# A change to a kernel

A Trainium2 kernel in Tile. Each change is traced through the code before it is run; then its result is given, and at the end why.

## The inputs

From the reference program:

~~~python
D_MODEL = 1024
BATCH = 1
SEQ = 512
DEPTH = 1
HEAD_DIM = 64
A_HEADS = 8
B_HEADS = 8
IDX_HEADS = 8
IDX_DIM = 64
DILATED_PATTERNS = ((128, 1), (512, 4), (2048, 16))
TOPK_MAX = 256
D_A = A_HEADS * HEAD_DIM
D_B = B_HEADS * HEAD_DIM
D_FF = ((8 * D_MODEL + 767) // 768) * 256
ROPE_THETA = 10000.0
RMS_EPS = 1e-6
BLOCK = 128
ATTN_SCALE = HEAD_DIM ** -0.5
IDX_SCALE = (IDX_DIM ** -0.5) * (IDX_HEADS ** -0.5)
IN_SPLITS = (D_A, D_A, D_A, D_B, HEAD_DIM, HEAD_DIM, IDX_HEADS * IDX_DIM, IDX_DIM, IDX_HEADS, D_MODEL, D_MODEL)
IN_OFFSETS = tuple(int(o) for o in np.cumsum(IN_SPLITS)[:-1])
D_IN = int(sum(IN_SPLITS))
kernel_name = 'hybrid_dilated_dsa_gated_block'
_drawn_inputs = setup_inputs
def setup_inputs(seed: int = 0) -> dict:
    key = jax.random.key(seed)
    ks = jax.random.split(key, 12)
    f32 = jnp.float32
    def dense(k, shape, fan_in):
        return jax.random.normal(k, shape, f32) * fan_in ** -0.5
    def gain(k, shape):
        return 1.0 + 0.02 * jax.random.normal(k, shape, f32)
    return {
        'x': jax.random.normal(ks[0], (BATCH, SEQ, D_MODEL), f32),
        'norm_mix': gain(ks[1], (DEPTH, D_MODEL)),
        'w_in': dense(ks[2], (DEPTH, D_MODEL, D_IN), D_MODEL),
        'w_up_a': dense(ks[3], (DEPTH, D_A, D_MODEL), D_A),
        'w_up_b': dense(ks[4], (DEPTH, D_B, D_MODEL), D_B),
        'w_out': dense(ks[5], (DEPTH, D_MODEL, D_MODEL), D_MODEL),
        'norm_ffn': gain(ks[6], (DEPTH, D_MODEL)),
        'w_gate': dense(ks[7], (DEPTH, D_MODEL, D_FF), D_MODEL),
        'w_up': dense(ks[8], (DEPTH, D_MODEL, D_FF), D_MODEL),
        'w_down': dense(ks[9], (DEPTH, D_FF, D_MODEL), D_FF),
        'norm_final': gain(ks[10], (D_MODEL,)),
    }
def setup_inputs(seed=0):
    import zlib
    import numpy as np
    out = dict(_drawn_inputs(seed))
    spreads = {}
    factors = {'norm_mix': 4.492, 'norm_ffn': 3.75, 'norm_final': 2.921}
    for name, (base, spread) in spreads.items():
        noise = np.random.default_rng([zlib.crc32(name.encode()), seed]).standard_normal(out[name].shape)
        drawn = base * np.exp(spread * noise) if base else spread * noise
        out[name] = __import__('jax').numpy.asarray(drawn.astype(out[name].dtype))
    for name, factor in factors.items():
        out[name] = (out[name] * factor).astype(out[name].dtype)
    return out
~~~

## The kernel

This version passes the check below.

~~~python
import math
from contextlib import ExitStack, contextmanager
import numpy as np
import concourse.bass as bass
import concourse.tile as tile
from concourse import mybir
from concourse._compat import with_exitstack
from concourse.masks import make_identity
F32 = mybir.dt.float32
F32R = mybir.dt.float32r
AF = mybir.ActivationFunctionType
ALU = mybir.AluOpType
P = 128
T = 512
D = 1024
KT = D // P
NB = T // P
HD = 64
NH = 8
DFF = 2816
NF = DFF // P
D_IN = 4808
TOPK = 128
EPS = 1e-6
NEG = -1.0e30
LOWEST = -3.0e38
ATTN_SCALE = HD ** -0.5
IDX_SCALE = (64 ** -0.5) * (8 ** -0.5)
QA, KA, VA, QB, KB, VB, QI, KI, WI, GA, GB = (
    0, 512, 1024, 1536, 2048, 2112, 2176, 2688, 2752, 2760, 3784)
@with_exitstack
def hybrid_block(ctx: ExitStack, tc: tile.TileContext, x, norm_mix, w_in, w_up_a, w_up_b, w_out,
                 norm_ffn, w_gate, w_up, w_down, norm_final, c_rope, c_ropeT, c_mask, out):
    nc = tc.nc
    x2 = x.rearrange("b t d -> (b t) d")
    out2 = out.rearrange("b t d -> (b t) d")
    win, wua, wub, wo = w_in[0], w_up_a[0], w_up_b[0], w_out[0]
    wg, wu, wd = w_gate[0], w_up[0], w_down[0]
    const = ctx.enter_context(tc.tile_pool(name="const", bufs=1))
    kp = ctx.enter_context(tc.tile_pool(name="kp", bufs=1))
    small = ctx.enter_context(tc.tile_pool(name="small", bufs=4))
    at_stack = ExitStack()
    wp = ctx.enter_context(tc.tile_pool(name="wp", bufs=1))
    ap = at_stack.enter_context(tc.tile_pool(name="ap", bufs=1))
    levels = {}
    @contextmanager
    def level(n):
        saved = tc.cur_priority
        tc.cur_priority = levels.get(n, 1000000 * n)
        try:
            yield
        finally:
            levels[n] = tc.cur_priority
            tc.cur_priority = saved
    def k2(dt=F32, name="k2"):
        return kp.tile([P, 512], dt, tag="k2", bufs=K2, name=name)
    K2 = 39
    RAW, WB = 5, 8
    NFP = 12
    TKL = 4
    VAB = 3
    LOWB = 1
    PRE = 2
    DV = 0
    LEAD = 8
    GAT = (1, 2, 5)
    UPA = 4
    RES = 4
    NQB = 20
    SW1, SW2 = (0,), (1,)
    SQD = (0, 1)
    WPER = (1, 0, 1)
    NWARM = 12
    W2A = 4
    SPB2 = 2
    PH = (-1,)
    IA, IB, IC = 3, 3, 3
    W2B = 4
    GSX, GSQ = 1, nc.sync
    WB0 = 2
    GTF = 1
    NSB = 2
    SQ = {0: (), 1: (0, 1), 2: (2, 3)}
    GROUPS = ((0,), (1,), (2, 3))
    KLP = 1
    SPA = (3, 3, 2, 1)
    SPB = 3
    TK = (1, 1, 1)
    DVE_T = 99
    MARGIN = 3
    ET = mybir.EngineType
    MENG = {ET.PE, ET.DVE, ET.Activation, ET.Pool}
    RT1, RT2, RT3 = 1, 1, 1
    PLO = [(0, 1)]
    PLOA = (1,)
    YB = 4
    DOTF = 1.0
    ident = const.tile([P, P], F32, name="ident")
    make_identity(nc, ident)
    xs = []
    tc.cur_priority = 1000000
    def load_x(b):
        halves = []
        for h in range(2):
            t = k2(name=f"x_{b}_{h}")
            nc.sync.dma_start(t, x2[b * P:(b + 1) * P, h * 512:(h + 1) * 512])
            halves.append(t)
        return halves
    WMAX = 512
    cnt = [0]
    MAN = [False]
    class Chunk:
        def __init__(self, src, cols, kts=KT, per=2, pool_lo=None):
            self.cols, self.kts, self.per, self.pool_lo = cols, kts, per, pool_lo
            self.n = sum(c for _, c in cols)
            self.sv = src.rearrange("(k p) c -> p k c", p=P)
            self.res, self.pending, self.fetched = [], None, []
        def done(self):
            return len(self.res) == self.kts and self.pending is None
        def view(self, tile_):
            return tile_[:, :self.per * self.n].rearrange("p (a c) -> p a c", a=self.per)
        def fetch(self):
            k0 = len(self.res) + self.per * len(self.fetched)
            raw = self.view(wp.tile([P, WMAX], F32, tag="raw", bufs=RAW, name="raw"))
            o = 0
            for c0, cn in self.cols:
                nc.sync.dma_start(raw[:, :, o:o + cn], self.sv[:, k0:k0 + self.per, c0:c0 + cn])
                o += cn
            self.fetched.append(raw)
        def more(self):
            if self.pending:
                raw, hi, lo = self.pending
                cnt[0] += 1
                who = self.pool_lo or PLO[0]
                eng = nc.gpsimd if who[cnt[0] % len(who)] else nc.vector
                eng.tensor_tensor(lo, raw, hi.bitcast(F32), op=ALU.subtract)
                self.pending = None
                return
            if not self.fetched:
                self.fetch()
            raw = self.fetched.pop(0)
            hi = self.view(wp.tile([P, WMAX], F32R, tag="whi", bufs=WB, name="whi"))
            lo = self.view(wp.tile([P, WMAX], F32R, tag="wlo", bufs=WB, name="wlo"))
            nc.scalar.activation(hi, raw, AF.Copy)
            self.res += [(hi[:, j], lo[:, j]) for j in range(self.per)]
            self.pending = (raw, hi, lo)
        def __getitem__(self, k):
            while k >= len(self.res) or (self.pending and k >= len(self.res) - self.per):
                self.more()
            return self.res[k]
    def chunk(*args, **kw):
        c = Chunk(*args, **kw)
        while not c.done():
            c.more()
        return c
    coming = []
    def ahead():
        while coming and coming[0].done():
            coming.pop(0)
        if coming:
            coming[0].more()
    def stream(*args, **kw):
        c = Chunk(*args, **kw)
        return lambda: c
    def mm3(o, l, r, start, stop):
        nc.tensor.matmul(o, l[0], r[0], start=start, stop=False)
        nc.tensor.matmul(o, l[1], r[0], start=False, stop=False)
        nc.tensor.matmul(o, l[0], r[1], start=False, stop=stop)
    ps = ctx.enter_context(tc.tile_pool(name="ps", bufs=1, space=bass.MemoryType.PSUM))
    def acc(name="acc"):
        return ps.tile([P, 512], F32, tag="acc", bufs=3, name=name)
    def trp(name="tr"):
        return ps.tile([P, 512], F32, tag="tr", bufs=2, name=name)
    def sps(name="s"):
        return ps.tile([P, 512], F32, tag="s", bufs=3, name=name)
    gs = const.tile([16, P], F32, name="gs")
    start = ExitStack()
    start.enter_context(tc.manual_schedule())
    warm = const.tile([P, 1], F32, name="warm")
    nc.scalar.activation(warm, ident[:, 0:1], AF.Sqrt)
    if GSX:
        xs.append(load_x(0))
    GSQ.dma_start(gs[0:8, :], norm_mix.rearrange("o (k p) -> (o k) p", p=P))
    GSQ.dma_start(gs[8:16, :], norm_ffn.rearrange("o (k p) -> (o k) p", p=P))
    if not GSX:
        xs.append(load_x(0))
    W_I1 = Chunk(win, [(QI, 256)], pool_lo=SW1)
    W_I2 = Chunk(win, [(QI + 256, 328)], per=1, pool_lo=SW2)
    for i in range(4):
        W_I1.fetch()
    for b in range(1, NB):
        xs.append(load_x(b))
    W_I2.fetch()
    rope = k2(name="rope").rearrange("p (b s d) -> p b s d", b=NB, s=2)
    nc.sync.dma_start(rope, c_rope)
    ropeT = ap.tile([P, 2, 512], F32, name="ropeT")
    wt = acc("warm")
    for _ in range(NWARM):
        nc.tensor.transpose(wt[:, :P], ident, ident)
    gT = const.tile([P, 16], F32, name="gT")
    def turn_g():
        gp = acc("gp")
        nc.tensor.transpose(gp[:, :16], gs, ident[:16, :16])
        nc.vector.tensor_copy(gT, gp[:, :16])
    if GTF:
        turn_g()
    def rstd_of(v, n, name, r=None, scaled=False):
        q = [small.tile([P, n], F32, tag=f"rstd{i}", name=f"{name}_{i}") for i in range(3)]
        t = small.tile([P, n], F32, tag="rstd_t", name=f"{name}_t")
        nc.scalar.activation(q[0], v, AF.Sqrt)
        nc.vector.reciprocal(q[0], q[0])
        for i, three in ((0, 3.0), (1, 12.0)):
            if n == 1:
                nc.vector.scalar_tensor_tensor(t, q[i], v, q[i], op0=ALU.mult, op1=ALU.mult)
            else:
                nc.vector.tensor_tensor(t, q[i], q[i], op=ALU.mult)
                nc.vector.tensor_tensor(t, t, v, op=ALU.mult)
            nc.vector.scalar_tensor_tensor(q[i + 1], t, three, q[i], op0=ALU.subtract, op1=ALU.mult)
        if scaled:
            return q[2]
        r = const.tile([P, n], F32, name=f"{name}_r") if r is None else r
        nc.vector.tensor_scalar(r, q[2], 0.0625, None, op0=ALU.mult)
        return r
    def mean_sq(s0, s1, n, name):
        v = small.tile([P, n], F32, tag="rstd_v", name=f"{name}_v")
        nc.vector.tensor_scalar(v, s0, 1.0 / D, EPS, op0=ALU.mult, op1=ALU.add)
        nc.vector.scalar_tensor_tensor(v, s1, 1.0 / D, v, op0=ALU.mult, op1=ALU.add)
        return v
    def row_bcast(r, name, alloc, pool=None):
        p_ = alloc("rb")
        for b in range(NB):
            nc.tensor.transpose(p_[:, b * P:(b + 1) * P], r[:, b:b + 1].to_broadcast([P, P]), ident)
        t = pool.tile([P, 512], F32, name=name) if pool else k2(name=name)
        nc.vector.tensor_copy(t, p_)
        return t
    hT = [(k2(F32R, f"hTh{k}"), k2(F32R, f"hTl{k}")) for k in range(KT)]
    rs1 = const.tile([P, NB], F32, name="rs1")
    def turn_x(bs, kk):
        n = len(bs)
        p_ = [alloc("xT") for alloc in ((trp, sps) if kk else (sps, trp))]
        for j in range(4):
            for i, b in enumerate(bs):
                k = kk + j
                nc.tensor.transpose(p_[j % 2][:, (j // 2 * n + i) * P:(j // 2 * n + i + 1) * P],
                                    xs[b][k // 4][:, (k % 4) * P:(k % 4 + 1) * P], ident)
        return p_
    def split_x(p_, bs, kk):
        n = len(bs)
        c = slice(bs[0] * P, (bs[-1] + 1) * P)
        for j in range(4):
            k = kk + j
            hi, lo = hT[k]
            src = p_[j % 2][:, j // 2 * n * P:(j // 2 + 1) * n * P]
            nc.scalar.activation(hi[:, c], src, AF.Copy, scale=gT[:, k:k + 1])
            nc.vector.scalar_tensor_tensor(lo[:, c], src, gT[:, k:k + 1], hi[:, c].bitcast(F32), op0=ALU.mult, op1=ALU.subtract)
            yield
    ssh = const.tile([P, NB, 2], F32, name="ssh")
    def square_x(b):
        for h in range(2):
            jk = ap.tile([P, 512], F32, tag="sm", bufs=4, name="junk")
            if SQD[h]:
                nc.vector.scalar_tensor_tensor(jk, xs[b][h], 1.0, xs[b][h], op0=ALU.mult, op1=ALU.mult, accum_out=ssh[:, b, h:h + 1])
            else:
                nc.scalar.activation(jk, xs[b][h], AF.Square, accum_out=ssh[:, b, h:h + 1])
    queue, later = [], []
    debt = [0.0]
    def defer(n, fn):
        if MAN[0]:
            later.append([n, fn])
        else:
            fn()
    def settle(n=1):
        for _ in range(n):
            for e in later:
                e[0] -= 1
            while any(e[0] <= 0 for e in later):
                i = next(i for i, e in enumerate(later) if e[0] <= 0)
                later.pop(i)[1]()
    def run_part():
        cost, part = queue.pop(0)
        part()
        settle()
        if MAN[0]:
            ahead()
        topk_some(TK[2])
        debt[0] -= cost
    def fill(us):
        debt[0] += us
        with level(3):
            while queue and debt[0] > 0:
                run_part()
        if not queue:
            debt[0] = min(debt[0], 0.0)
    def drain(until=0):
        with level(3):
            while len(queue) > until:
                run_part()
            if not queue:
                settle(9)
        debt[0] = 0.0
    def proj_parts(get_w, n, b, done, alloc=None):
        p_ = []
        def part(k0):
            if k0 == 0:
                p_.append((alloc or acc)("proj"))
            W = get_w()
            for k in range(k0, k0 + 4):
                hi, lo = hT[k]
                mm3(p_[0][:, :n], (hi[:, b * P:(b + 1) * P], lo[:, b * P:(b + 1) * P]), W[k], k == 0, k == KT - 1)
            if k0 + 4 == KT:
                done(p_[0])
        return [(12 * n / 2400, lambda k0=k0: part(k0)) for k0 in (0, 4)]
    def lazily(make):
        got = []
        def get():
            if not got:
                got.append(make())
            return got[0]
        return get
    def rope_to(z, src, nh, b):
        r = rs1[:, b:b + 1]
        s3 = src.rearrange("p (h d) -> p h d", d=HD)
        if nh <= 4:
            t1 = k2(name="t1")
            t1, t2 = t1[:, :nh * HD], t1[:, 256:256 + nh * HD]
        else:
            t1, t2 = k2(name="t1")[:, :nh * HD], k2(name="t2")[:, :nh * HD]
        t13 = t1.rearrange("p (h d) -> p h d", d=HD)
        t23 = t2.rearrange("p (h d) -> p h d", d=HD)
        C = rope[:, b, 0, :].unsqueeze(1).to_broadcast([P, nh, HD])
        Sn = rope[:, b, 1, 0:32].unsqueeze(1).to_broadcast([P, nh, 32])
        Sp = rope[:, b, 1, 32:64].unsqueeze(1).to_broadcast([P, nh, 32])
        nc.vector.scalar_tensor_tensor(t13, s3, r, C, op0=ALU.mult, op1=ALU.mult)
        nc.vector.scalar_tensor_tensor(t23[:, :, 0:32], s3[:, :, 32:64], r, Sn, op0=ALU.mult, op1=ALU.mult)
        nc.vector.scalar_tensor_tensor(t23[:, :, 32:64], s3[:, :, 0:32], r, Sp, op0=ALU.mult, op1=ALU.mult)
        nc.gpsimd.tensor_tensor(z, t1, t2, op=ALU.add)
    HALF = [slice(0, 64), slice(64, 128)]
    HALF = [slice(0, 64), slice(64, 128)]
    def queries(z, name):
        q = [k2(F32R, f"{name}{h}") for h in range(2)]
        for h, r in enumerate(HALF):
            nc.scalar.activation(q[h][r, :], z[r, :], AF.Copy)
        def low():
            for h, r in enumerate(HALF):
                nc.vector.tensor_tensor(q[h][HALF[1 - h], :], z[r, :], q[h][r, :].bitcast(F32), op=ALU.subtract)
        defer(1, low)
        return q
    def key_pair(z, name):
        hi, lo = k2(F32R, name + "h"), k2(F32R, name + "l")
        nc.scalar.activation(hi, z, AF.Copy)
        nc.vector.tensor_tensor(lo, z, hi.bitcast(F32), op=ALU.subtract)
        return (hi, hi), (lo, lo)
    def keys(z, name):
        hi, lo = [[k2(F32R, f"{name}{h}{x}") for h in range(2)] for x in "hl"]
        for h, r in enumerate(HALF):
            nc.scalar.activation(hi[h][r, :], z[r, :], AF.Copy)
            nc.scalar.activation(hi[h][HALF[1 - h], :], z[r, :], AF.Copy)
        def low():
            for h, r in enumerate(HALF):
                (nc.gpsimd if KLP else nc.vector).tensor_tensor(lo[h][r, :], z[r, :], hi[h][r, :].bitcast(F32), op=ALU.subtract)
                nc.scalar.activation(lo[h][HALF[1 - h], :], lo[h][r, :].bitcast(F32), AF.Copy)
        defer(1, low)
        return hi, lo
    def key_twice(z, name):
        hi, lo = k2(F32R, name + "h"), k2(F32R, name + "l")
        r = HALF[0]
        for o in HALF:
            nc.scalar.activation(hi[o, :], z[r, :], AF.Copy)
        def low():
            for o in HALF:
                nc.vector.tensor_tensor(lo[o, :], z[r, :], hi[r, :].bitcast(F32), op=ALU.subtract)
        defer(1, low)
        return (hi, hi), (lo, lo)
    def heads_T(zs, slot, name):
        p_ = acc(name)
        for b in range(NB):
            nc.tensor.transpose(p_[:, b * P:(b + 1) * P], zs[b][:, slot * P:(slot + 1) * P], ident)
        return p_
    def slot_parts(get_w, m, done):
        p_ = []
        def part(k0):
            if k0 == 0:
                p_.append(acc("slot"))
            W = get_w()
            for k in range(k0, k0 + 2):
                mm3(p_[0], (W[k][0][:, m * P:(m + 1) * P], W[k][1][:, m * P:(m + 1) * P]), hT[k], k == 0, k == KT - 1)
            if k0 + 2 == KT:
                done(p_[0])
        return [(6 * 512 / 2400, lambda k0=k0: part(k0)) for k0 in range(0, KT, 2)]
    def rope_T(p_, rows, then):
        raw, sw, z = kp.tile([P, 512], F32, tag="rp", bufs=2, name="raw"), k2(name="sw"), k2(name="z")
        nc.scalar.activation(raw, p_, AF.Copy)
        for i in range(rows // 32):
            o = 32 * (i ^ 1)
            nc.sync.dma_start(sw[32 * i:32 * i + 32, :], raw[o:o + 32, :])
        r = slice(0, rows)
        def straight():
            (nc.vector if RT1 else nc.gpsimd).tensor_tensor(z[r, :], raw[r, :], ropeT[r, 0, :], op=ALU.mult)
        def crossed():
            (nc.vector if RT2 else nc.gpsimd).tensor_tensor(sw[r, :], sw[r, :], ropeT[r, 1, :], op=ALU.mult)
            (nc.vector if RT3 else nc.gpsimd).tensor_tensor(z[r, :], z[r, :], sw[r, :], op=ALU.add)
            defer(1, lambda: then(z))
        defer(1, straight)
        defer(3, crossed)
        return raw
    def idx_parts(res, tiles):
        zs = lazily(lambda: [k2(name=f"z1_{b}") for b in range(2)] + [k2(name=f"z2_{b}") for b in range(NB)])
        z1 = lambda b: zs()[b // 2][:, (b % 2) * 256:(b % 2 + 1) * 256]
        z2 = lambda b: zs()[2 + b][:, :384]
        def done1(p_, b):
            rope_to(z1(b), p_[:, :256], 4, b)
        def done2(p_, b):
            rope_to(z2(b)[:, :320], p_[:, :320], 5, b)
            nc.gpsimd.tensor_copy(z2(b)[:, 320:384], z2(b)[:, 256:320])
            nc.vector.tensor_scalar(tiles[:, b, :], p_[:, 320:328], rs1[:, b:b + 1], IDX_SCALE, op0=ALU.mult, op1=ALU.mult)
        first = [proj_parts(lambda: W_I1, 256, b, lambda p_, b=b: roped.append(lambda: done1(p_, b)), sps if b >= SPB2 else None) for b in range(NB)]
        second = [proj_parts(lambda: W_I2, 328, b, lambda p_, b=b: done2(p_, b)) for b in range(NB)]
        def turn(i, z, slot):
            return [(0.43, lambda: res.__setitem__(i, (queries if i else key_pair)(heads_T([z(b) for b in range(NB)], slot, f"idx{i}"), f"idx{i}")))]
        return (first, second, [turn(1, z1, 0), turn(2, z1, 1)], [turn(0, z2, 2), turn(3, z2, 0), turn(4, z2, 1)])
    def mqa_parts(res):
        ws = [stream(win, [(QB + 256 * c, 256)]) for c in range(2)] + [stream(win, [(KB, 128)], per=4)]
        def done_q(i, p_):
            rope_T(p_, P, lambda z: res.__setitem__(1 + i, queries(z, f"qB{i}")))
        def done_kv(p_):
            kv.append(rope_T(p_, HD, lambda z: res.__setitem__(0, key_twice(z, "kB"))))
        def turn_v():
            t_ = acc("vT")
            for b in range(NB):
                nc.tensor.transpose(t_[:, b * HD:(b + 1) * HD], kv[0][HALF[1], b * P:(b + 1) * P], ident[HALF[1], HALF[1]])
            v = vb()
            for b in range(NB):
                src = t_[:, b * HD:(b + 1) * HD]
                nc.scalar.activation(v[:, b, 0:64], src, AF.Copy, scale=rs1[:, b:b + 1])
                nc.vector.scalar_tensor_tensor(v[:, b, 64:128], src, rs1[:, b:b + 1],
                                               v[:, b, 0:64].bitcast(F32), op0=ALU.mult, op1=ALU.subtract)
        kv = []
        return ([slot_parts(ws[2], 0, done_kv)] +
                [slot_parts(ws[i // 2], i % 2, lambda p_, i=i: done_q(i, p_)) for i in range(4)], [(0.43, turn_v)], ws)
    va = {}
    def va_parts(c):
        get_w = stream(win, [(VA + 256 * c, 256)])
        def done(p_, b):
            for pr in (2 * c, 2 * c + 1):
                if b == 0:
                    va[pr] = ap.tile([P, NB, 2, P], F32R, tag="va", bufs=VAB, name=f"va{pr}")
                src = p_[:, pr % 2 * P:(pr % 2 + 1) * P].rearrange("p (s d) -> p s d", s=2)
                vh, vl = va[pr][:, b, :, 0:64], va[pr][:, b, :, 64:128]
                nc.scalar.activation(vh, src, AF.Copy, scale=rs1[:, b:b + 1])
                defer(1, lambda vl=vl, src=src, vh=vh: nc.vector.scalar_tensor_tensor(
                    vl, src, rs1[:, b:b + 1], vh.bitcast(F32), op0=ALU.mult, op1=ALU.subtract))
        return [proj_parts(get_w, 256, b, lambda p_, b=b: done(p_, b)) for b in range(NB)], get_w
    qkA = {}
    def qka_parts(pr):
        get_w = stream(win, [(QA + P * pr, P), (KA + P * pr, P)])
        qkA[pr] = {}
        def done(m, p_):
            rope_T(p_, P, lambda z: qkA[pr].__setitem__(m, (keys if m else queries)(z, f"qk{m}A{pr}")))
        return [slot_parts(get_w, m, lambda p_, m=m: done(m, p_)) for m in range(2)], get_w
    def gate_parts(base, c, store):
        get_w = stream(win, [(base + c * 256, 256)])
        def part(m, k0, p_):
            if k0 == 0:
                p_.append(acc("gate"))
            W = get_w()
            for k in range(k0, k0 + 2):
                l = (W[k][0][:, m * P:(m + 1) * P], W[k][1][:, m * P:(m + 1) * P])
                mm3(p_[0], l, hT[k], k == 0, k == KT - 1)
            if k0 + 2 == KT:
                t = k2(name="gate")
                nc.vector.tensor_tensor(t, p_[0], rb1[0], op=ALU.mult)
                defer(1, lambda: nc.scalar.activation(t, t, AF.Tanh, scale=0.5))
                store.append(t)
        res = []
        for m in range(2):
            p_ = []
            res.append([(6 * 512 / 2400, lambda m=m, k0=k0, p_=p_: part(m, k0, p_)) for k0 in range(0, KT, 2)])
        return res, get_w
    def flat(*lists):
        return [x for l in lists for x in l]
    def qk(o, q, k, half, b, w):
        qs = slice(b * P, (b + 1) * P)
        return [(o[:, :w], q[half][:, qs], part[half][:, :w]) for part in k]
    def qk_units(units, name):
        tiles = [sps(name) for _ in units]
        mms = [qk(t, q, k, half, b, (b + 1) * P) for t, (q, k, half, b) in zip(tiles, units)]
        for i in range(2):
            for m in mms:
                nc.tensor.matmul(*m[i], start=i == 0, stop=i == 1)
        return tiles
    zero = const.tile([P, P], F32, name="zero")
    nc.gpsimd.memset(zero, 0.0)
    maskb = {0: const.tile([P, P], F32, name="maskb0")}
    nc.gpsimd.affine_select(out=maskb[0], in_=zero, compare_op=ALU.is_ge, fill=NEG, base=0,
                            pattern=[[-1, P]], channel_multiplier=1)
    top, cur = {}, {}
    def topk_ops():
        for r in range(TOPK // 8):
            for b in (3, 2, 1):
                src = score[b] if r == 0 else cur[b]
                yield nc.vector.max(top[b][:, 8 * r:8 * r + 8], src[:, :(b + 1) * P])
            if r < TOPK // 8 - 1:
                for b in (3, 2, 1):
                    w = (b + 1) * P
                    src = score[b] if r == 0 else cur[b]
                    yield nc.vector.match_replace(cur[b][:, :w], top[b][:, 8 * r:8 * r + 8], src[:, :w], LOWEST)
        for b in (3, 2, 1):
            w = (b + 1) * P
            thr = top[b][:, TOPK - 1:TOPK]
            need = small.tile([P, 1], F32, name="need")
            e0 = ap.tile([P, TOPK], F32, tag="e0", bufs=1, name="e0")
            yield nc.vector.tensor_scalar(e0, top[b], thr, None, op0=ALU.is_equal, op1=ALU.add, accum_out=need)
            eq = ap.tile([P, 512], F32, tag="eq", bufs=1, name="eq")[:, :w]
            yield nc.vector.tensor_scalar(eq, score[b][:, :w], thr, None, op0=ALU.is_equal)
            cs = cur[b][:, :w]
            yield nc.vector.tensor_tensor_scan(cs, eq, eq, 0.0, op0=ALU.add, op1=ALU.bypass)
            yield nc.vector.scalar_tensor_tensor(eq, cs, need, eq, op0=ALU.is_le, op1=ALU.mult)
            yield nc.vector.scalar_tensor_tensor(eq, score[b][:, :w], thr, eq, op0=ALU.is_gt, op1=ALU.add)
            yield nc.vector.tensor_scalar(score[b][:, :w], eq, 1.0, -NEG, op0=ALU.subtract, op1=ALU.mult)
            maskb[b] = score[b]
    topk = []
    def topk_some(n):
        with level(TKL):
            for _ in range(n):
                if topk and next(topk[0], None) is None:
                    topk.clear()
    PTW = 3 * 384 + 512
    def pt_view(t, j0, n, c0, c):
        v = bass.AP(tensor=t.tensor, offset=t.offset + j0 * 384 + c0, ap=[t.ap[0], [384, n], [1, c]])
        return v
    class Head:
        def __init__(self, q, k, half, mask, v, store):
            self.q, self.k, self.half, self.mask, self.v, self.store = q, k, half, mask, v, store
            self.ph = self.pl = None
        def softmax(self, p_, b):
            w = (b + 1) * P
            sm = ap.tile([P, 512], F32, tag="sm", bufs=4, name="sm")[:, :w]
            st = small.tile([P, 3], F32, name="st", bufs=8)
            nc.vector.tensor_tensor_reduce(sm, p_[:, :w], self.mask(b), -ATTN_SCALE, 3.0e38, ALU.add, ALU.min, st[:, 0:1])
            nc.scalar.activation(sm, sm, AF.Exp, bias=st[:, 0:1], scale=-1.0, accum_out=st[:, 1:2])
            return sm, st
        def normalise(self, sm, st):
            nc.vector.reciprocal(st[:, 2:3], st[:, 1:2])
            nc.gpsimd.tensor_scalar(sm, sm, st[:, 2:3], 1.0, op0=ALU.mult, op1=ALU.mult)
        def turn(self, sm, b):
            if self.ph is None:
                self.ph = ap.tile([P, PTW], F32R, tag="pth", bufs=2, name="pth")
                self.pl = ap.tile([P, PTW], F32R, tag="ptl", bufs=2, name="ptl")
            t_ = trp("pT")
            for j in range(b + 1):
                nc.tensor.transpose(t_[:, j * P:(j + 1) * P], sm[:, j * P:(j + 1) * P], ident)
            oh = pt_view(self.ph, 0, b + 1, b * P, P)
            ol = pt_view(self.pl, 0, b + 1, b * P, P)
            t3 = t_[:, :(b + 1) * P].rearrange("p (j c) -> p j c", c=P)
            nc.scalar.activation(oh, t3, AF.Copy)
            return lambda: nc.vector.tensor_tensor(ol, t3, oh.bitcast(F32), op=ALU.subtract)
        def values(self):
            y = sps("y")
            for j in range(NB):
                ph, pl = (t[:, j * 512:j * 384 + 512] for t in (self.ph, self.pl))
                v = self.v(j)
                if j == NB - 1:
                    nc.tensor.matmul(y[0:64, j * P:], v[:, 0:64], pl, start=False, stop=False)
                nc.tensor.matmul(y[:, j * P:], v, ph, start=j == 0, stop=j == NB - 1)
                if j < NB - 1:
                    nc.tensor.matmul(y[0:64, j * P:], v[:, 0:64], pl, start=False, stop=False)
            low = ap.tile([64, 512], F32, tag="low", bufs=LOWB, name="low")
            nc.scalar.activation(low, y[64:128, :], AF.Copy)
            to = self.store()
            return lambda: nc.vector.tensor_tensor(to, y[0:64, :], low, op=ALU.add)
    heads = {}
    turning, ready = [], []
    def attn_step(t, make, us):
        units = []
        for half, u in ((0, t), (1, t - 2)):
            if 0 <= u < 32:
                if u % 4 == 0:
                    heads[half] = make(u // 4, half)
                units.append((heads[half], 3 - u % 4))
        with level(2):
            tiles = qk_units([(h.q, h.k, h.half, b) for h, b in units], "sc") if units else []
            new = [(h, *h.softmax(p_, b), b) for (h, b), p_ in zip(units, tiles)]
            topk_some(TK[0])
            late = [h.values() for h in ready]
            ready.clear()
            for h, sm, st, b in turning:
                late.append(h.turn(sm, b))
                if b == 0:
                    ready.append(h)
            for h, sm, st, b in new:
                h.normalise(sm, st)
            for fn in late:
                topk_some(TK[1])
                fn()
            turning[:] = new
        fill(us)
    def split(y):
        yh, yl = k2(F32R, "yh"), k2(F32R, "yl")
        nc.scalar.activation(yh, y, AF.Copy)
        nc.vector.tensor_tensor(yl, y, yh.bitcast(F32), op=ALU.subtract)
        return yh, yl
    def up_tile(W, y, m, p_):
        for k in range(4):
            l = (W[k][0][:, m * P:(m + 1) * P], W[k][1][:, m * P:(m + 1) * P])
            mm3(p_, l, y[k], k == 0, k == 3)
        return p_
    def up_parts(get_w, y, m, j):
        p_ = []
        def part(k0):
            if k0 == 0:
                p_.append(acc("up"))
            W = get_w()
            for k in range(k0, k0 + 2):
                mm3(p_[0], (W[k][0][:, j * P:(j + 1) * P], W[k][1][:, j * P:(j + 1) * P]), y[k], k == 0, k == 3)
            if k0 == 2:
                nc.vector.scalar_tensor_tensor(mA[m], mA[m], 1.0, p_[0], op0=ALU.add, op1=ALU.mult)
        return [(6 * 512 / 2400, lambda k0=k0: part(k0)) for k0 in (0, 2)]
    yA, yB = {}, {}
    mA, mB, mT = [], [], []
    vb = lazily(lambda: ap.tile([P, NB, P], F32R, name="vb"))
    def head_of(pr, half):
        rows = HALF[half]
        def store():
            if half == 0:
                if pr < 4:
                    yA[pr] = kp.tile([P, 512], F32, tag="y", bufs=YB, name=f"A{pr}y")
                else:
                    yB[pr - 4] = ap.tile([P, 512], F32, tag="eq" if pr == 7 else "cur", bufs=1 if pr == 7 else 3, name=f"B{pr}y")
            return (yA[pr] if pr < 4 else yB[pr - 4])[rows, :]
        if pr < 4:
            q, k = qkA[pr][0], qkA[pr][1]
            return Head(q, k, half, lambda b: lc[:, (3 - b) * P:], lambda j: va[pr][:, j, half], store)
        return Head(bT[pr - 3], bT[0], half, lambda b: maskb[b][:, :(b + 1) * P], lambda j: vb()[:, j], store)
    wis = const.tile([P, NB, 8], F32, name="wis")
    idxT, bT = {}, {}
    roped = []
    first, second, turn1, turn2 = idx_parts(idxT, wis)
    (V0, _), (P0, _) = va_parts(0), qka_parts(0)
    def weights(n, limit):
        for _ in range(n):
            if not W_I1.done():
                W_I1.more()
            elif len(W_I2.res) < limit or W_I2.pending:
                W_I2.more()
    def turns(bs):
        return [(lambda kk=kk: turned.append((turn_x(bs, kk), kk))) for kk in (0, 4)]
    turned = []
    for t in turns(GROUPS[0]):
        t()
    if not GTF:
        turn_g()
    for bs, after in zip(GROUPS, GROUPS[1:] + ((),)):
        if bs[0] == 0:
            weights(WB0, 0)
        for p_, kk in turned:
            for _ in split_x(p_, bs, kk):
                weights(WPER[bs[0]], 4 if bs[0] else 0)
        turned.clear()
        todo = turns(after) if after else []
        for b in bs:
            for _, part in first[b]:
                part()
                if todo:
                    todo.pop(0)()
        for b in SQ[bs[0]]:
            square_x(b)
    weights(W2A, 8)
    rstd_of(mean_sq(ssh[:, :, 0], ssh[:, :, 1], NB, "rs1"), NB, "rs1", rs1)
    weights(W2B, 8)
    for f in roped:
        f()
        weights(2, 8)
    start.close()
    pe_order = ExitStack()
    pe_order.enter_context(tc.manual_schedule(engines={mybir.EngineType.PE}))
    nc.sync.dma_start(ropeT, c_ropeT)
    queue += flat(*second[:NSB])
    drain()
    rb1 = [row_bcast(rs1, "rb1", acc)]
    for i in range(2):
        nc.gpsimd.tensor_tensor(ropeT[:, i, :], ropeT[:, i, :], rb1[0], op=ALU.mult)
    queue += flat(turn1[0], *second[NSB:NSB + 1], turn1[1], *second[NSB + 1:], P0[0][:IA], turn2[0], P0[0][IA:IB], turn2[1], P0[0][IB:IC], turn2[2], P0[0][IC:])
    drain()
    lc = ap.tile([P, 512], F32, name="lc")
    nc.sync.dma_start(lc, c_mask)
    queue += flat(P0[1], *V0)
    score = {}
    for b in (3, 2, 1):
        w = (b + 1) * P
        score[b] = sc = ap.tile([P, 512], F32, tag="score", bufs=3, name=f"score{b}")
        sp = k2(name="scorep") if PH[0] >= 0 else None
        for hp in range(4):
            for s, p_ in enumerate(qk_units([(idxT[1 + hp], idxT[0], s, b) for s in range(2)], "dots")):
                h = 2 * hp + s
                rl = ap.tile([P, 512], F32, tag="sm", bufs=4, name="relu")
                nc.scalar.activation(rl[:, :w], p_[:, :w], AF.Relu)
                eng, to = (nc.gpsimd, sp) if h in PH else (nc.vector, sc)
                if h == 0 or h == PH[0]:
                    eng.tensor_scalar(to[:, :w], rl[:, :w], wis[:, b, h:h + 1], 1.0, op0=ALU.mult, op1=ALU.mult)
                else:
                    eng.scalar_tensor_tensor(to[:, :w], rl[:, :w], wis[:, b, h:h + 1], to[:, :w], op0=ALU.mult, op1=ALU.add)
                if sp is not None and h == NH - 1:
                    nc.vector.tensor_tensor(sc[:, :w], sc[:, :w], sp[:, :w], op=ALU.add)
            fill(DOTF)
        nc.gpsimd.affine_select(out=sc[:, b * P:w], in_=sc[:, b * P:w], compare_op=ALU.is_ge, fill=LOWEST, base=0,
                                pattern=[[-1, P]], channel_multiplier=1)
    drain()
    for b in (3, 2, 1):
        top[b] = const.tile([P, TOPK], F32, name=f"top{b}")
        cur[b] = ap.tile([P, 512], F32, tag="cur", bufs=3, name=f"cur{b}")
    topk.append(topk_ops())
    PLO[0] = PLOA
    (P1, w1), (P2, w2), (P3, w3) = [qka_parts(pr) for pr in (1, 2, 3)]
    V1, wv1 = va_parts(1)
    B, TV, (*wq, wkv) = mqa_parts(bT)
    G, wg_ = zip(*[gate_parts(base, c, store) for base, store in ((GA, mA), (GB, mB)) for c in range(4)])
    seq = [flat(*P1), flat(*P2), flat(*P3), B[0], flat(*V1), flat(*B[1:3]), flat(*B[3:], TV)]
    for i, at in enumerate(GAT):
        seq[at] = seq[at] + flat(*G[i])
    queue += flat(*seq)
    order = [c() for c in (w1, w2, w3, wkv, wv1, *wq, *wg_)]
    for g in G[len(GAT):]:
        queue += flat(*g)
    yS = []
    for c in range(UPA):
        get_u = stream(wua, [(c * 256, 256)], kts=4)
        order.append(get_u())
        for j in range(2):
            queue += up_parts(get_u, yS, 2 * c + j, j)
    if UPA:
        def split_a(i):
            return (0.0, lambda: yS.append(split(yA[i])))
        at = len(queue) - 4 * UPA
        for i in range(4):
            queue.insert(at - SPA[i] + i, split_a(i))
        def split_b(i):
            return (0.0, lambda: yBs.append(split(yB[i])))
        at = len(queue) - SPB
        for i in range(3):
            queue.insert(at + i, split_b(i))
    yBs = []
    total = len(queue)
    until = {t: total - queue.index(part) - 1 for t, part in ((3, P1[1][-1]), (7, P2[1][-1]), (11, V1[3][-1]), (15, TV[0]))}
    until = {t: n - MARGIN for t, n in until.items()}
    until[16] = until[15]
    coming += order
    with level(3):
        for _ in range(LEAD):
            ahead()
    drain(total - queue.index(P1[0][PRE]) - 1)
    dv_order = ExitStack()
    if DV:
        dv_order.enter_context(tc.manual_schedule(engines=MENG))
        MAN[0] = True
    else:
        topk_some(999)
    costs = sum(c for c, _ in queue[:len(queue) - until[16]])
    qa = costs / 15.5
    qb = sum(c for c, _ in queue[len(queue) - until[16]:len(queue) - RES]) / NQB
    for t in range(36):
        if t in until and len(queue) > until[t]:
            drain(until[t])
        if t == 16:
            topk_some(999)
        if t == DVE_T:
            dv_order.close()
            MAN[0] = False
        attn_step(t, head_of, qa if t < 16 else qb)
        if t == 34:
            drain(RES)
    with level(2):
        for fn in [h.values() for h in ready]:
            fn()
    drain()
    dv_order.close()
    MAN[0] = False
    pe_order.close()
    tc.cur_priority = 8000000
    PLO[0] = (0, 1)
    x1 = [load_x(b) for b in range(NB)]
    yA = yS or [split(yA[i]) for i in range(4)]
    for c in range(UPA, 4):
        U = chunk(wua, [(c * 256, 256)], kts=4)
        for j in range(2):
            t = mA[2 * c + j]
            u_ = up_tile(U, yA, j, acc("up"))
            nc.vector.scalar_tensor_tensor(t, t, 1.0, u_, op0=ALU.add, op1=ALU.mult)
    yB = yBs + [split(yB[i]) for i in range(len(yBs), 4)]
    for c in range(4):
        U = chunk(wub, [(c * 256, 256)], kts=4)
        us = [acc("up") for j in range(2)]
        for ks in ((0, 1, 2), (3,)):
            for j in range(2):
                for k in ks:
                    mm3(us[j], (U[k][0][:, j * P:(j + 1) * P], U[k][1][:, j * P:(j + 1) * P]), yB[k], k == 0, k == 3)
        for j in range(2):
            m = 2 * c + j
            t, t2, u_ = mA[m], mB[m], us[j]
            nc.vector.scalar_tensor_tensor(t2, t2, 1.0, u_, op0=ALU.add, op1=ALU.mult)
            nc.vector.tensor_tensor(t, t, t2, op=ALU.add)
            hi, lo = k2(F32R, f"mh{m}"), k2(F32R, f"ml{m}")
            nc.scalar.activation(hi, t, AF.Copy)
            nc.vector.tensor_tensor(lo, t, hi.bitcast(F32), op=ALU.subtract)
            mT.append((hi, lo))
    at_stack.close()
    fp = ctx.enter_context(tc.tile_pool(name="fp", bufs=1))
    ssh2 = const.tile([P, NB, 2], F32, name="ssh2")
    XT = (acc, trp)
    h2 = []
    for h in range(2):
        W = chunk(wo, [(512 * h, 512)], per=1)
        po = [alloc("x1") for alloc in ((sps, sps, sps, trp) if h == 0 else (trp, sps, sps, sps))]
        for k in range(KT):
            for b in range(NB):
                mm3(po[b], (mT[k][0][:, b * P:(b + 1) * P], mT[k][1][:, b * P:(b + 1) * P]), W[k], k == 0, k == KT - 1)
        for b in range(NB):
            nc.vector.scalar_tensor_tensor(x1[b][h], po[b], 0.5, x1[b][h], op0=ALU.mult, op1=ALU.add)
        for k in range(4 * h, 4 * h + 4):
            t_ = (XT[h])("x1T")
            for b in range(NB):
                nc.tensor.transpose(t_[:, b * P:(b + 1) * P], x1[b][h][:, (k % 4) * P:(k % 4 + 1) * P], ident)
            hi, lo = k2(F32R, f"h2h{k}"), k2(F32R, f"h2l{k}")
            nc.scalar.activation(hi, t_, AF.Copy, scale=gT[:, 8 + k:9 + k])
            nc.vector.scalar_tensor_tensor(lo, t_, gT[:, 8 + k:9 + k], hi.bitcast(F32), op0=ALU.mult, op1=ALU.subtract)
            h2.append((hi, lo))
        for b in range(NB):
            jk = k2(name="junk")
            nc.scalar.activation(jk, x1[b][h], AF.Square, accum_out=ssh2[:, b, h:h + 1])
    rs2 = rstd_of(mean_sq(ssh2[:, :, 0], ssh2[:, :, 1], NB, "rs2"), NB, "rs2")
    rb2 = row_bcast(rs2, "rb2", trp, fp)
    gF = fp.tile([P, D], F32, name="gF")
    actT = []
    for f in range(0, NF, 2):
        G = []
        W = chunk(wg, [(f * P, 256)])
        for j in range(2):
            p_ = acc("g")
            for k in range(KT):
                mm3(p_, (W[k][0][:, j * P:(j + 1) * P], W[k][1][:, j * P:(j + 1) * P]), h2[k], k == 0, k == KT - 1)
            g = fp.tile([P, 512], F32, tag="g", bufs=3, name="g")
            nc.vector.tensor_tensor(g, p_, rb2, op=ALU.mult)
            nc.scalar.activation(g, g, AF.Silu)
            G.append(g)
        W = chunk(wu, [(f * P, 256)])
        for j in range(2):
            p_ = acc("u")
            for k in range(KT):
                mm3(p_, (W[k][0][:, j * P:(j + 1) * P], W[k][1][:, j * P:(j + 1) * P]), h2[k], k == 0, k == KT - 1)
            u = fp.tile([P, 512], F32, tag="u", bufs=2, name="u")
            nc.vector.tensor_tensor(u, p_, rb2, op=ALU.mult)
            nc.vector.tensor_tensor(u, u, G[j], op=ALU.mult)
            if f < NFP:
                hi, lo = fp.tile([P, 512], F32R, name=f"ah{f + j}"), fp.tile([P, 512], F32R, name=f"al{f + j}")
            else:
                tag = "y" if f + j >= NF - 2 else "rp" if f + j == NF - 3 else "k2"
                hi, lo = [kp.tile([P, 512], F32R, tag=tag, bufs={"y": YB, "rp": 2, "k2": K2}[tag], name=f"a{n}{f + j}") for n in "hl"]
            nc.scalar.activation(hi, u, AF.Copy)
            nc.vector.tensor_tensor(lo, u, hi.bitcast(F32), op=ALU.subtract)
            actT.append((hi, lo))
    nc.sync.dma_start(gF, bass.AP(tensor=norm_final.tensor, offset=norm_final.offset, ap=[[0, P], [1, D]]))
    banks = [trp, trp, sps, sps, sps, acc, acc, acc]
    po = {(b, h): banks[2 * b + h](f"o{b}{h}") for b in range(NB) for h in range(2)}
    LAST = 4
    W = {}
    for f in range(NF):
        for h in range(2):
            W[f, h] = chunk(wd[f * P:(f + 1) * P], [(512 * h, 512)], kts=1, per=1)[0]
        if f < NF - LAST:
            for b in range(NB):
                for h in range(2):
                    mm3(po[b, h], (actT[f][0][:, b * P:(b + 1) * P], actT[f][1][:, b * P:(b + 1) * P]), W[f, h], f == 0, False)
    for i in range(2):
        nc.gpsimd.tensor_scalar(gF[:, i * 512:(i + 1) * 512], gF[:, i * 512:(i + 1) * 512], 0.0625, 1.0, op0=ALU.mult, op1=ALU.mult)
    for b in range(NB):
        v = None
        for h in range(2):
            for f in range(NF - LAST, NF):
                mm3(po[b, h], (actT[f][0][:, b * P:(b + 1) * P], actT[f][1][:, b * P:(b + 1) * P]), W[f, h], False, f == NF - 1)
            o = x1[b][h]
            nc.vector.tensor_tensor(o, po[b, h], o, op=ALU.add)
            ss = small.tile([P, 1], F32, name="ss3")
            jk = fp.tile([P, 512], F32, tag="g", bufs=3, name="jk")
            nc.scalar.activation(jk, o, AF.Square, accum_out=ss)
            nc.gpsimd.tensor_tensor(o, o, gF[:, h * 512:(h + 1) * 512], op=ALU.mult)
            v2 = small.tile([P, 1], F32, name="v3")
            nc.vector.tensor_scalar(v2, ss, 1.0 / D, EPS if v is None else v, op0=ALU.mult, op1=ALU.add)
            v = v2
        rs3 = rstd_of(v, 1, f"rs3_{b}", scaled=True)
        nc.vector.tensor_scalar(x1[b][0], x1[b][0], rs3, None, op0=ALU.mult)
        nc.sync.dma_start(out2[b * P:(b + 1) * P, 0:512], x1[b][0])
        nc.scalar.activation(x1[b][1], x1[b][1], AF.Copy, scale=rs3)
        nc.sync.dma_start(out2[b * P:(b + 1) * P, 512:1024], x1[b][1])
def _constants():
    half = HD // 2
    inv = (10000.0 ** (-np.arange(half) / half)).astype(np.float32)
    ang = np.arange(T, dtype=np.float32)[:, None] * inv[None, :]
    c, s = np.cos(ang.astype(np.float64)), np.sin(ang.astype(np.float64))
    tab = np.stack([np.concatenate([c, c], 1), np.concatenate([-s, s], 1)], 1).astype(np.float32)
    tabT = np.ascontiguousarray(np.tile(tab.transpose(2, 1, 0), (2, 1, 1)))
    tab = np.ascontiguousarray(tab.reshape(NB, P, 2, HD).transpose(1, 0, 2, 3))
    d = 384 + np.arange(P)[:, None] - np.arange(512)[None, :]
    n = (d <= 128).astype(int) + (d % 4 == 0) + (d % 16 == 0)
    n[d < 0] = 0
    mask = np.where(n > 0, np.log(np.maximum(n, 1)) / ATTN_SCALE, NEG).astype(np.float32)
    return tab, tabT, mask
_INS = ['x', 'norm_mix', 'w_in', 'w_up_a', 'w_up_b', 'w_out', 'norm_ffn', 'w_gate', 'w_up', 'w_down', 'norm_final']
_OUTS = [((1, 512, 1024), 'float32')]
def kernel(**inputs):
    import concourse.bacc as _bacc
    from concourse.bass_utils import run_bass_kernel_spmd as _run
    nc = _bacc.Bacc("TRN2", target_bir_lowering=False, num_devices=1)
    arrays, args = {}, []
    c_rope, c_ropeT, c_mask = _constants()
    given = {name: np.ascontiguousarray(inputs[name]) for name in _INS}
    given.update(c_rope=c_rope, c_ropeT=c_ropeT, c_mask=c_mask)
    for name, a in given.items():
        arrays[f"in_{name}"] = a
        args.append(nc.dram_tensor(f"in_{name}", a.shape, mybir.dt.from_np(a.dtype), kind="ExternalInput").ap())
    for i, (shape, dtype) in enumerate(_OUTS):
        args.append(nc.dram_tensor(f"out_{i}", shape, mybir.dt.from_np(np.dtype(dtype)), kind="ExternalOutput").ap())
    with tile.TileContext(nc) as tc:
        hybrid_block(tc, *args)
    r = _run(nc, [arrays], core_ids=[0])
    return r.results[0]["out_0"]
~~~

## The check

Each version is built for the chip and then run in the instruction-level simulator with its race detector on. The run must end, and the outputs must be finite and agree with the reference within bounds. A version can fail by a data race, a semaphore race, a deadlock, NaN or inf, wrong values, a read of memory that it has not written, or a refusal by the build. The simulator fills memory that was never written with NaN and refuses most reads of bytes that still belong to an earlier tile. Tile gives a tile its slot at its first write; tiles of one tag take their slots in the order in which the code first writes them, while other ready work may be reordered; a deadlock over slots is found when the kernel is built.

## Change 1, to the kernel above

~~~diff
--- before.py
+++ after.py
@@ -63,7 +63,6 @@
     PRE = 2
     DV = 0
     LEAD = 8
-    GAT = (1, 2, 5)
     UPA = 4
     RES = 4
     NQB = 20
@@ -280,8 +279,7 @@
         cost, part = queue.pop(0)
         part()
         settle()
-        if MAN[0]:
-            ahead()
+        ahead()
         topk_some(TK[2])
         debt[0] -= cost
     def fill(us):
@@ -672,7 +670,7 @@
         weights(2, 8)
     start.close()
     pe_order = ExitStack()
-    pe_order.enter_context(tc.manual_schedule(engines={mybir.EngineType.PE}))
+    pe_order.enter_context(tc.manual_schedule(engines={mybir.EngineType.PE, mybir.EngineType.SP}))
     nc.sync.dma_start(ropeT, c_ropeT)
     queue += flat(*second[:NSB])
     drain()
@@ -714,13 +712,14 @@
     V1, wv1 = va_parts(1)
     B, TV, (*wq, wkv) = mqa_parts(bT)
     G, wg_ = zip(*[gate_parts(base, c, store) for base, store in ((GA, mA), (GB, mB)) for c in range(4)])
-    seq = [flat(*P1), flat(*P2), flat(*P3), B[0], flat(*V1), flat(*B[1:3]), flat(*B[3:], TV)]
-    for i, at in enumerate(GAT):
-        seq[at] = seq[at] + flat(*G[i])
-    queue += flat(*seq)
-    order = [c() for c in (w1, w2, w3, wkv, wv1, *wq, *wg_)]
-    for g in G[len(GAT):]:
-        queue += flat(*g)
+    first_half = [(P1, w1), (P2, w2), (G[0], wg_[0]), (P3, w3), (G[1], wg_[1]), (B[:1], wkv), (V1, wv1),
+                  (B[1:3] + [TV], wq[0]), (G[2], wg_[2]), (G[3], wg_[3])]
+    second_half = [(B[3:], wq[1])] + list(zip(G[4:], wg_[4:]))
+    order = []
+    for parts, get in first_half + second_half:
+        queue += flat(*parts)
+        order.append(get())
+    half = len(flat(*[flat(*parts) for parts, _ in first_half]))
     yS = []
     for c in range(UPA):
         get_u = stream(wua, [(c * 256, 256)], kts=4)
@@ -740,9 +739,10 @@
             queue.insert(at + i, split_b(i))
     yBs = []
     total = len(queue)
-    until = {t: total - queue.index(part) - 1 for t, part in ((3, P1[1][-1]), (7, P2[1][-1]), (11, V1[3][-1]), (15, TV[0]))}
+    until = {t: total - queue.index(part) - 1 for t, part in
+             ((3, P1[1][-1]), (7, P2[1][-1]), (11, V1[3][-1]), (15, TV[0]), (23, B[3][-1]), (27, B[4][-1]))}
     until = {t: n - MARGIN for t, n in until.items()}
-    until[16] = until[15]
+    until[16] = total - half
     coming += order
     with level(3):
         for _ in range(LEAD):
~~~

### Trace

1. Diff hunks in order.
 - `GAT` goes; its only reader also goes in a later hunk.
 - `run_part` calls `ahead()` on every part. It touches tags raw (5), whi and wlo (8 each), and the order of weight DMAs.
 - `pe_order` now also puts SP in code order from `start.close()` to `pe_order.close()`.
 - The part queue is rebuilt as `first_half` and `second_half`. `order` follows the same sequence, and `half` counts the first-half parts. This moves k2, va, rp and acc allocations.
 - `until` gains t=23 and t=27, and `until[16] = total - half`.

2. Are the new names and shapes sound? `B[:1]` is a list of one slot list and `B[1:3] + [TV]` is three lists, so `flat(*parts)` yields tuples. `ws` is q0, q1, kv, so `(*wq, wkv)` gives `wq[0]` to slots i=0,1 and `wq[1]` to i=2,3 through `ws[i // 2]`. That matches `(B[1:3] + [TV], wq[0])` and `(B[3:], wq[1])`. `G` stays in base order, so `mA` fills before `mB`. The outer `half` shadows nothing, since `head_of` and `attn_step` bind their own.

3. Part counts: P1, P2, G0, P3 and G1 are 8 each (40). Then wkv 4 (44), V1 8 (52), B[1:3] with TV 9 (61), G2 and G3 16 (77). So `half` is 77. The second half is B[3:] 8, G4 to G7 32, and 16 up parts, plus 7 splits inserted near the end, all beyond index 77. `total - half` therefore leaves exactly the second half.

4. Are queries and keys in place when a head starts? A pair pr starts at t=4*pr with `heads[half] = make(...)`.
 - pr 1 and 2 are drained at t=3 and t=7.
 - pr 3 needs P3 and V1; V1 is drained at t=11 and P3 lies before it.
 - pr 4 and 5 need B[0], B[1], B[2] and TV; the t=15 drain covers them.
 - pr 6 at t=24 needs `bT[3]`, which B[3] sets, drained at t=23. pr 7 at t=28 needs B[4], drained at t=27.
 `n - MARGIN` means three more parts run, not three fewer. `defer` runs at once because `MAN[0]` stays False, so the dictionary entries exist.

5. Could a split read y rows too early? `split_a` sits around the last gate. The second half runs at about (56-3)/20 = 2.65 parts a step from t=16, so it is reached near t=30; `yA[3]` has both halves by t=19. For `split_b(2)`: pr 6 half 1 finishes its values at t=31, and the part is among the last four (`RES`), held to about t=34. The drains at 23 and 27 find B done by about t=19, so they do not push the queue ahead. Rows are written before they are read.

6. Does `ahead()` overrun the weight slots? A chunk of four pairs takes 8 `more()` calls, and a qka, gate or V chunk has 8 parts. wkv with per=4 takes 4 calls over 4 parts; an up chunk 4 over 4. The pace thus equals consumption, with the `LEAD` of 8. At P1's start w1 holds four pairs; at its end w2 holds four more, eight in all, equal to `WB`. P2's first part then loads w3 pair 0, whose slot holds w1 pair 0, last read by PE in code already emitted. TV and the splits add at most 8 calls, four pairs.

7. The serious question is whether SP in order can block behind that. A raw DMA n waits for the subtract of n-5, which waits for the whi/wlo slot of n-13. Even with four extra pairs of lead, pair n-13 was read by PE parts already emitted, and those wait on nothing later on SP. The `order` list follows the part order exactly, so first writes of whi and consumption agree. No cycle there.

8. The other SP users in the queued parts are the `sw` DMAs in `rope_T`. Each waits for a `raw` copy of a slot already emitted on PE, and for a k2 slot. A k2 shortage could now hold weights back, so k2 is counted against 39. hT 16 and rb1 1 are constant (17).
 - P3 ends near t=6: 17, pairs 1 and 2 at 6 each, G0 2, P3's q 2: 33; with sw, z and four keys 39.
 - kB near t=8.6: pair 1's half 0 has gone at t=7; the set is 36, and z plus two keys reach 39 after sw frees.
 - B[1] near t=11: 35, and four more make 39, then 37; pair 2's half 0 frees at t=11.
 - G3 done at t=16: 17 + 8 gates + pair 3's half 1 (3) + bT0, 1, 2 (6) = 34.
 - B[3], B[4]: 38 at the peak, then 35 at about t=19.
 - G4 to G7 add 8 while bT1 and bT2 free 4 by t=25 and bT3 2 by t=29: 37.
 Counts touch 39 but waits, where they occur, are on PE reads already emitted or only a few parts ahead.

9. Can such a wait close a cycle near the end? `split_a` takes eight k2 tiles around the last gate. hT pairs free as the last gate's parts run, and those parts do not wait for yS; the up parts come afterwards. Their weights are loaded ahead, and no `sw` DMA remains after B[4], so SP is not held by k2 there.

10. Tag va has 3 slots for four pairs: va3 is written near t=9, and va0's last `values` is at t=7 in code. Tag rp has 2: kv's raw is held from wkv to `turn_v`, now only past B[1] and B[2] rather than four slots. If B[2]'s raw had to wait for kv's, the TV transposes follow on PE with a third acc slot and need no SP work.

11. Does ordering SP expose a data hazard? Tile emits the semaphores for RAW, WAR and WAW, and the reorder removes none. The Trainium skill says DMA completion is not FIFO per issuing engine, so correctness must rest on those waits rather than on SP order, and nothing in the diff does otherwise. `ropeT` and `lc` are loaded ahead of their uses on the same basis.

12. Weighing: no certain fault appears. The riskiest new element is SP in order with `sw` DMAs ahead of weight DMAs. It is closed by `order.append(get())`, built in the same loop as `queue += flat(*parts)`, together with the k2 count staying within 39. The remaining danger is a deadlock over slots found by the build. The forecast is a pass.

Verdict before the run: it passes the check (chance of passing: 77 in 100).

### Result

The version passed the check. It also gave the right result on a Trainium2 chip.

## Why change 1 passed

A near version deadlocked:

~~~text
DeadlockException: Deadlock detected!
Tile whi_1602 (needed by I-1604, InstActivation from kernel.py::144) is waiting for a slot of tag 'whi' (without tag= or offset=, a tile's tag is its name) of pool 'wp' (bufs=8); all of that tag's slots are held by whi_1393, whi_1412, whi_1449, whi_1492, whi_1528, whi_1540, whi_1545, whi_1590.
Tile raw_1714 (needed by I-1715, InstDMACopy from kernel.py::127) is waiting for a slot of tag 'raw' (without tag= or offset=, a tile's tag is its name) of pool 'wp' (bufs=5); all of that tag's slots are held by raw_1600, raw_1605, raw_1628, raw_1646, raw_1696.
[cut]
~~~

From that version to this one:

~~~diff
--- before.py
+++ after.py
@@ -64,5 +64,4 @@
     DV = 0
     LEAD = 8
-    GAT = (1, 2, 5)
     UPA = 4
     RES = 4
@@ -714,11 +713,12 @@
     B, TV, (*wq, wkv) = mqa_parts(bT)
     G, wg_ = zip(*[gate_parts(base, c, store) for base, store in ((GA, mA), (GB, mB)) for c in range(4)])
-    seq = [flat(*P1), flat(*P2), flat(*P3), B[0], flat(*V1), flat(*B[1:3]), flat(*B[3:], TV)]
-    for i, at in enumerate(GAT):
-        seq[at] = seq[at] + flat(*G[i])
-    queue += flat(*seq)
-    order = [c() for c in (w1, w2, w3, wkv, wv1, *wq, *wg_)]
-    for g in G[len(GAT):]:
-        queue += flat(*g)
+    first_half = [(P1, w1), (P2, w2), (G[0], wg_[0]), (P3, w3), (G[1], wg_[1]), (B[:1], wkv), (V1, wv1),
+                  (B[1:3] + [TV], wq[0]), (G[2], wg_[2]), (G[3], wg_[3])]
+    second_half = [(B[3:], wq[1])] + list(zip(G[4:], wg_[4:]))
+    order = []
+    for parts, get in first_half + second_half:
+        queue += flat(*parts)
+        order.append(get())
+    half = len(flat(*[flat(*parts) for parts, _ in first_half]))
     yS = []
     for c in range(UPA):
@@ -740,7 +740,8 @@
     yBs = []
     total = len(queue)
-    until = {t: total - queue.index(part) - 1 for t, part in ((3, P1[1][-1]), (7, P2[1][-1]), (11, V1[3][-1]), (15, TV[0]))}
+    until = {t: total - queue.index(part) - 1 for t, part in
+             ((3, P1[1][-1]), (7, P2[1][-1]), (11, V1[3][-1]), (15, TV[0]), (23, B[3][-1]), (27, B[4][-1]))}
     until = {t: n - MARGIN for t, n in until.items()}
-    until[16] = until[15]
+    until[16] = total - half
     coming += order
     with level(3):
~~~

Every queued part calls `ahead()`, which loads `coming[0]` into the eight `whi` and eight `wlo` slots. A slot is released only when PE, held in code order, has read its tile. Where the tiles loaded early and those needed at once exceed the eight slots, prefetch order must therefore follow consumption order. The line that ensures it is `order.append(get())`, in the same loop as `queue += flat(*parts)`.

The near version interleaved by `GAT = (1, 2, 5)` but built `order` as `w1, w2, w3, wkv, wv1, *wq, *wg_`. After P2 the queue held G[0], while prefetch had already loaded w3 and went on to wkv. Traced through the code: four w3 tiles, G[0] pairs 0 to 2 and the first wkv tile fill eight slots. The second wkv tile and G[0] pair 3 then find none. Pair 0 is released by the gate's second pass, which PE reaches after pair 3; w3 is read later still. The message shows this shape: `whi_1602`, which an InstActivation needs, waits for a slot with all eight held, and `raw_1714` backs up behind it. Which chunks own the eight ids is not named, so that assignment is likely.

The kernel at the top had the same mismatch, protected by `if MAN[0]:`: with `DV = 0` only `LEAD` prefetch calls ran. The deciding rule, first writes of a tag in code order against PE reads, rests on the slot rule given under the check and on PE's order under `pe_order`; the message shows the slots running out.

The trace in hindsight. Steps 6 and 7 decided it: the call count matches the part count, and "The `order` list follows the part order exactly" is the property that the near version lacks. Recounted and sound: `half` at 77, 8 calls against 8 parts, n-13 from 5 plus 8 slots, and the k2 peaks of 39.

Step 1 is false in "its only reader also goes": `GAT` was read on two lines, `enumerate(GAT)` and `G[len(GAT):]`. Step 6 is false in "P2's first part then loads w3 pair 0": in this version `order` runs w1, w2, `wg_[0]`, w3, so that part loads pair 0 of G[0]. Loading w3 there is what the near version did. The slot argument of step 6 holds all the same, since w1 pair 0 has been read by then.

Step 12 names `sw` DMAs ahead of weight DMAs as the riskiest element; the near run exhausted `whi`, though the closing line quoted is the right one. The pass settles the doubt in steps 8 to 10 about k2, va and rp slots for this build.

To carry over. When a change turns on prefetch at every work part, compare the prefetch list with the order in which an in-order engine consumes the chunks, and count slots at the first place where they differ.
